# A change to a kernel

A Trainium2 kernel in raw Bass. Each change is traced through the code before it is run; then its result is given, and at the end why.

## The inputs

From the reference program:

~~~python
D_MODEL = 1024
BATCH = 1
SEQ = 256
DEPTH = 2
PLE_DIM = 256
GRID_W = 64
NA_HEADS = 8
NA_HEAD_DIM = 64
NA_ROWS = 8
NA_COLS = 16
NA_BAND = 2 * NA_COLS
NA_NCB = GRID_W // NA_COLS
NA_WIDTH = NA_HEADS * NA_HEAD_DIM
MLA_HEADS = 8
MLA_NOPE = 64
MLA_ROPE = 32
MLA_V = 64
MLA_Q_LORA = 768
MLA_KV_LORA = 256
MLA_WIDTH = MLA_HEADS * MLA_V
ROPE_THETA = 10000.0
Q_BLOCK = 128
N_IN = 3 * NA_WIDTH + MLA_Q_LORA + MLA_KV_LORA + MLA_ROPE + 2 * D_MODEL
D_FF = 2816
N_EXPERTS = 8
TOP_K = 2
D_FF_EXPERT = 3584
N_DENSE = (DEPTH + 1) // 2
N_MOE = DEPTH // 2
DEEPNORM_ALPHA = (2 * DEPTH) ** 0.25
DEEPNORM_BETA = (8 * DEPTH) ** -0.25
LN_EPS = 1e-5
RMS_EPS = 1e-6
MASK_VALUE = -1e30
DEPTH_2 = 1
HEAD_DIM = 64
N_HEADS_A = 4
N_HEADS_C = 4
N_HEADS_D = 4
CONV_CH = 4 * HEAD_DIM
CONV_K = 3
MIX_WIDTH = (N_HEADS_A + N_HEADS_C + N_HEADS_D) * HEAD_DIM + CONV_CH
N_GROUPS = MIX_WIDTH // HEAD_DIM
BLOCK = 128
CMP_LEN = 32
CMP_STRIDE = 16
CMP_HIDDEN = 256
SEL_BLOCK = 64
N_SELECT = 16
def setup_inputs(seed=0):
    out = dict(first_inputs(seed))
    for name, value in second_inputs(seed + 1).items():
        if name != "x":
            out[name + "_2"] = value
    return out
def setup_inputs(seed=0):
    import zlib
    import numpy as np
    out = dict(_drawn_inputs(seed))
    spreads = {}
    factors = {'b_gate': 8.0,
     'q_norm_g': 8.0,
     'w_uq': 2.714,
     'kv_norm_g': 8.0,
     'na_rpb': 8.0,
     'moe_b_router': 3.648,
     'b_gate_2': 8.0,
     'g_q_nsa_2': 8.0,
     'g_k_cmp_2': 8.0,
     'g_k_slc_2': 8.0,
     'g_k_win_2': 8.0,
     'pe_k_cmp_2': 7.783,
     'g_q_dil_2': 8.0,
     'g_k_dil_2': 8.0,
     'g_out_2': 3.729,
     'g_ffn_2': 4.663}
    for name, (base, spread) in spreads.items():
        noise = np.random.default_rng([zlib.crc32(name.encode()), seed]).standard_normal(out[name].shape)
        drawn = base * np.exp(spread * noise) if base else spread * noise
        out[name] = jnp.asarray(drawn.astype(out[name].dtype))
    for name, factor in factors.items():
        out[name] = (out[name] * factor).astype(out[name].dtype)
    return out
~~~

## The kernel

This version passes the check below. Parts that the changes do not touch are left out, as marked.

~~~python
from contextlib import ExitStack
import numpy as np
import concourse.bass as bass
from concourse import mybir
from concourse.alu_op_type import AluOpType as ALU
F32 = mybir.dt.float32
F32R = mybir.dt.float32r
I32 = mybir.dt.int32
U32 = mybir.dt.uint32
ACT = mybir.ActivationFunctionType
AX_X = mybir.AxisListType.X
P = 128
# ... lines 13 to 15 left out
DT = D // P
# ... lines 17 to 38 left out
EXPERTS, FFE = 8, 3584
FET = FFE // P
BIAS_ROWS = 6
A_H, C_H, D_H = 4, 4, 4
# ... lines 43 to 48 stand in the diff
for _n, _w in (("qa", 256), ("kca", 64), ("vca", 64), ("ksa", 64), ("vsa", 64), ("kwa", 64), ("vwa", 64),
               ("gta", 12), ("cvb", 256), ("cvc", 256), ("cvu", 256), ("qc", 256), ("kc", 256), ("vc", 256),
               ("qd", 256), ("kd", 256), ("vd", 256)):
    COL2[_n] = (_at, _w)
# ... lines 53 to 65 left out
def ffn_order(f_tiles):
    pairs, downs = f_tiles // 2, -(-f_tiles // 4)
# ... lines 68 to 98 left out
CONST_W = {"ident": 128, "ones": 128, "head_mean": 128, "before": 128, "from_here": 128,
# ... lines 100 to 116 left out
def shape_constants():
# ... lines 118 to 122 left out
    put("ones", 1.0)
# ... lines 124 to 162 left out
class Counts:
    def __init__(self):
        self.a = self.d = self.w = self.m = self.u = self.block = self.unit = self.pair = self.step = 0
def build(nc, t):
    with ExitStack() as ctx:
# ... lines 168 to 173 left out
        def sem(name):
            return ctx.enter_context(nc.semaphore(name))
# ... lines 176 to 200 left out
        def tiles(ap, n):
            return ap.rearrange("p (t s) -> p t s", t=n)
        def const(name):
            return consts[:, slice(*CONST_AT[name])]
# ... lines 205 to 221 left out
        in_x = [parts(name, "weight_ring", [P, DT, SEQ], SLOT * RING + 2048 * i) for i, name in enumerate(("layer_in_short", "layer_in_rest"))]
# ... lines 223 to 238 left out
        shorts = [parts(f"expert_short{i}", of, [P, 2048], first) for i, (of, first) in enumerate(
# ... lines 240 to 271 left out
        GROUP_A, GROUP_CONV, GROUP_STICK, GROUP_D = range(4)
# ... lines 273 to 283 left out
        dve_ps = [ctx.enter_context(nc.psum_tensor(f"dve_ps{i}", [P, 512], F32)) for i in range(2)]
        job_ps = [ctx.enter_context(nc.psum_tensor(f"job_ps{i}", [P, 512], F32)) for i in range(4)]
        score_ps, turn_ps, out_ps = job_ps[0:2], job_ps[2], job_ps[3]
        acc_ps = job_ps
        mix_ps = dve_ps + score_ps
        def acc(j):
            return acc_ps[j // 2][:, (j % 2) * SEQ:(j % 2 + 1) * SEQ]
# ... lines 291 to 297 left out
        down_used = sem("down_used")
# ... lines 299 to 336 left out
        cmp_swapped, keys_swapped = sem("cmp_swapped"), sem("keys_swapped")
        windows_ready, heads_normed, conv_step, conv_done = (
            sem("windows_ready"), sem("heads_normed"), sem("conv_step"), sem("conv_done"))
        mix_root_ready, gate_summed, gate_ready, merge_gates_ready = (
# ... lines 341 to 347 stand in the diff
        def halves(src):
            k, n = src.shape[1], src.shape[2]
            def dmas(slot):
                dst = slot[:, 0:k * n].rearrange("p (k n) -> p k n", k=k)
                h = k // 2
                return [(dst[:, 0:h, :], src[:, 0:h, :]), (dst[:, h:k, :], src[:, h:k, :])]
            return dmas
        def pair_block(w1, w3, p1, p3):
            def dmas(slot):
                return [(tiles(slot[:, i * 2048:(i + 1) * 2048], DT), panel(w, p * 256, (p + 1) * 256))
                        for i, (w, p) in enumerate(((w1, p1), (w3, p3)))]
            return dmas
        def two_panels(w, c0):
            def dmas(slot):
                return [(tiles(slot[:, i * 2048:(i + 1) * 2048], DT), panel(w, c0 + i * 256, c0 + (i + 1) * 256)) for i in range(2)]
            return dmas
        def split_panels(w, c0, c1):
            def dmas(slot):
                middle = c0 + 256
                return [(tiles(slot[:, 0:2048], DT), panel(w, c0, middle)),
                        (tiles(slot[:, 2048:2048 + DT * (c1 - middle)], DT), panel(w, middle, c1))]
            return dmas
        def down_block(w2, g, f_tiles):
            f1 = min(4 * g + 4, f_tiles)
            return halves(w2[4 * g * P:f1 * P, :].rearrange("(f p) n -> p f n", p=P))
        def ple_block(l):
            def dmas(slot):
                return [(tiles(slot[:, 0:2 * D], 2), panel(t["w_ple"][l], 0, D)),
# ... lines 376 to 378 left out
        def ffn_plan(w1, w3, w2, f_tiles):
            return [(pair_block(w1, w3, i, i), "AADD") if kind == "pair" else
                    (down_block(w2, i, f_tiles), "W" * (min(4, f_tiles - 4 * i) // 2)) for kind, i in ffn_order(f_tiles)]
        def lat_blocks(l):
            return [(0, 256), (256, 512), (512, 1024)] if l == 0 else [(0, 512), (512, 1024)]
        def ffn_units(f_tiles, n):
            a, d, w, units = n.a, n.d, n.w, []
            for i, (kind, g) in enumerate(ffn_order(f_tiles)):
# ... lines 387 to 389 left out
                else:
                    for c in range(min(4, f_tiles - 4 * g) // 2):
                        w += 1
                        units.append(("w2", n.block + i, c, 2 * g + c, (down_used, w)))
            return units
        def layer_plan(l):
            w = t["w_in"][l]
            out = [(halves(panel(w, COL_LAT + c0, COL_LAT + c1)), "D" * ((c1 - c0) // P)) for c0, c1 in lat_blocks(l)]
            out += [(two_panels(w, COL_Q), "AAAA"), (two_panels(w, COL_K), "DDDD"), (None, "AA"),
                    (halves(panel(w, COL_ROPE, COL_ROPE + P)), "D"), (two_panels(w, COL_V), "AA"),
                    (halves(panel(t["w_uq"][l], 0, 384)), "AAA"), (halves(panel(t["w_uq"][l], 384, 768)), "AAA"),
                    (halves(panel(t["w_ukv"][l], 0, 1024)), "D" * NOPE_TILES + "DAA"), (None, "D")]
            out += [(two_panels(w, COL_GATE + 512 * i), "AAAA") for i in range(4)]
            out += [(halves(panel(t["w_na_o"][l], 0, D)), "D" * DT), (halves(panel(t["w_mla_o"][l], 0, D)), "D" * DT)]
            out += [(halves(panel(t["w_out"][l], 512 * i, 512 * (i + 1))), "UU") for i in range(2)]
# ... lines 405 to 407 left out
            out += [(halves(panel(t["w_ple_gate"][l], 512 * i, 512 * (i + 1))), "AA") for i in range(2)]
# ... lines 409 to 411 left out
        def loads_of(plan):
            return sum(dmas is not None for dmas, _ in plan)
        plan = layer_plan(0)
        queries_at = [len(lat_blocks(0))]
        ffn_first = [loads_of(plan)]
        ple_block_at = [loads_of(plan) - 3]
        plan += ffn_plan(t["ffn_w1"][0], t["ffn_w3"][0], t["ffn_w2"][0], FT)
        queries_at.append(loads_of(plan) + len(lat_blocks(1)))
        plan += layer_plan(1)
        ple_block_at.append(loads_of(plan) - 3)
        router_at = len(plan) - 3
        plan += [(None, "D")]
        before_moe = loads_of(plan)
        plan += [(None, "A")]
        w = t["w_in_2"]
        in2_at = offsets({i: width for i, width in enumerate(IN2_WIDTHS)})[0]
        first_in2 = loads_of(plan)
        for i, what in enumerate(("DDAAA", "AA", "AA", "AAAA", "AA", "AA")):
            plan += [(halves(panel(w, *in2_at[i])) if i == 0 else split_panels(w, *in2_at[i]), what)]
        plan += [(None, "DDDD"), (halves(panel(t["w1_k_cmp"], 0, CMP_HID)), "A"), (halves(panel(t["w1_v_cmp"], 0, CMP_HID)), "A"),
                 (None, "DDAADDAAADAAA")]
        plan += [(halves(panel(t["w_out_2"], 512 * i, 512 * (i + 1))), "MM") for i in range(2)]
        ffn_first.append(loads_of(plan))
        plan += [(None, "A")] + ffn_plan(t["w_gate_2"], t["w_up_2"], t["w_down_2"], FFT2)
        blocks, n, tiles_before = [], Counts(), []
        for at, (dmas, what) in enumerate(plan):
            if dmas:
                tiles_before.append((n.a, n.d))
            n.a, n.d, n.w, n.m, n.u = [at + what.count(kind) for at, kind in zip((n.a, n.d, n.w, n.m, n.u), "ADWMU")]
            if at == router_at:
                x_tok_at = n.a
            if dmas:
                blocks.append((dmas, {"A": (act_tile_ready, n.a), "D": (dve_tile_ready, n.d),
                                      "W": (down_used, n.w), "M": (mix_ready, n.m), "U": (merged_unit_used, n.u)}[what[-1]]))
        total = n
# ... lines 447 to 484 left out
        def add_job(**job):
            jobs.append(dict(dict(keys=SEQ, bias=None, slope=0.0, times=None, vis=None, gate=None, add=False, normed=None, rope=None), **job))
# ... lines 487 to 499 left out
        for swapped in range(2):
            for h in range(A_H):
                window = (h + swapped) % 2
                add_job(kind="far", k=kk[rows(h), swapped, :], v=[(vw if window else vs)[:, i, :] for i in range(QT)],
                        bias=const2["dist"], gate=gate_of[:, :, h, 1 + window], add=swapped == 1,
# ... lines 505 to 509 left out
        for h in range(A_H):
            add_job(kind="far", k=k_cmp[rows(h), :], v=[v_cmp[0:N_CMP, :]], keys=N_CMP, bias=const2["dist_cmp"],
                    vis=const2["vis_cmp"], gate=gate_of[:, :, h, 0], add=True, normed=(heads_normed, 2), **into[h])
# ... lines 513 to 517 left out
        def _(sp):
            def load(i):
                dmas, _ = blocks[i]
                for dst, src in dmas(ring[:, i % RING, :]):
                    sp.dma_start(dst, src).then_inc(weights_here[i % RING], 16)
            def load_expert_block(e, b, base):
                kind, g = MOE_ORDER[b]
                for c in range(2):
                    half = slice(c * 2048, (c + 1) * 2048)
                    sp.dma_start(ring[:, moe_slot(b), half], t[f"moe_{kind}"][e][g][:, half]).then_inc(moe_here[b % SLOTS], 16)
            def load_experts(turn):
                base = EXPERTS * turn
                for b in range(SLOTS):
                    if turn == 0:
                        sp.wait_ge(*(in_units(LAYERS - 1)[-1][2] if b < 2 else blocks[before_moe - SLOTS + b][1]))
                    else:
                        sp.wait_ge(*moe_used(MOE_BLOCKS - SLOTS + b, base - 1))
                    load_expert_block(0, b, base)
                def rest(e):
                    for b in range(SLOTS, MOE_BLOCKS):
                        sp.wait_ge(*moe_used(b - SLOTS, e + base))
                        load_expert_block(e, b, base)
                with sp.Fori(0, EXPERTS - 1) as e:
                    rest(e)
                    for b in range(SLOTS):
                        sp.wait_ge(*moe_used(MOE_BLOCKS - SLOTS + b, e + base))
# ... lines 544 to 548 left out
            sp.dma_start(x[:, 0:h, :], x_rows_of[:, 0:h, :]).then_inc(x_here[0], 16)
            sp.dma_start(first, first_src).then_inc(first_weights, 16)
            sp.dma_start(x[:, h:DT, :], x_rows_of[:, h:DT, :]).then_inc(x_here[1], 16)
            for i in range(2):
                sp.dma_start(second[:, 2 * i:2 * i + 2, :], second_src[:, 2 * i:2 * i + 2, :]).then_inc(weights_here[0], 16)
            for i in range(1, before_moe):
                if i >= RING:
                    sp.wait_ge(*blocks[i - RING][1])
                load(i)
            load_experts(0)
            sp.wait_ge(overflow_ready, 1)
            more = sp.value_load(overflow[0:1, 0:1], min_val=0, max_val=1)
            with sp.If(more > 0):
                for turn in range(1, PASSES):
                    load_experts(turn)
                sp.wait_ge(*moe_used(MOE_BLOCKS - 1, PASSES * EXPERTS - 1))
            for i in range(before_moe, len(blocks)):
                if i < before_moe + RING:
                    sp.wait_ge(*moe_used(MOE_BLOCKS - RING + i - before_moe, EXPERTS - 1))
                else:
# ... lines 569 to 578 stand in the diff
                pool.dma_start(arena_bias[:, :], t["na_rpb"][l]).then_inc(bias_loaded, 16)
            def mask_bias(l):
                pool.wait_ge(bias_loaded, 16 * (l + 1))
                flat = arena_bias[:, :].rearrange("p (n c) -> p n c", c=GRID_W)
                mask = const("na_mask").unsqueeze(1).to_broadcast([P, NA_H * BIAS_ROWS, GRID_W])
                nc.gpsimd.tensor_tensor(flat, flat, mask, ALU.add).then_inc(bias_masked, 1)
# ... lines 585 to 647 left out
            def step(ins):
                nonlocal steps
                steps += 1
                ins.then_inc(conv_step, 1)
                pool.wait_ge(conv_step, steps)
            pool.wait_ge(act_tile_done, conv_inputs - 1)
            step(nc.gpsimd.memset(gu[:, :, 0:2], 0.0))
            step(nc.gpsimd.tensor_tensor(gu[:, :, 2:2 + SEQ], gu[:, :, 2:2 + SEQ], cvc, ALU.mult))
            cw = param("conv_w")
            for k in range(3):
# ... lines 658 to 660 left out
                step(m)
                if k:
                    step(nc.gpsimd.tensor_tensor(conv, conv, tap, ALU.add))
# ... lines 664 to 666 left out
        def _(pe):
# ... lines 668 to 686 left out
            def product(out, lhs, rhs, first=True, last=True, after=None):
                for k in range(len(lhs)):
                    if after:
                        pe.wait_ge(*after(k))
                    m = nc.tensor.matmul(out, lhs[k], rhs[k], start=first and k == 0, stop=last and k == len(lhs) - 1)
# ... lines 692 to 703 left out
            def norm_sum(matrix, src, after=None):
                product(act_bank()[:, 0:SEQ], [matrix] * len(src), src, after=after).then_inc(act_tile_ready, 1)
# ... lines 706 to 716 left out
            def attention(first, pairs, fill):
# ... lines 718 to 736 left out
                def turn(a):
# ... lines 738 to 741 left out
                    for kt in range(len(j["v"])):
                        ks = min(P, j["keys"])
                        for i in range(QT):
                            m = nc.tensor.transpose(turn_ps[0:ks, kt * SEQ + i * P:kt * SEQ + (i + 1) * P],
                                                    probs[:, a % 2, i, kt * P:kt * P + ks], const("ident"))
                    m.then_inc(probsT_ready, 1)
                def values(p):
# ... lines 749 to 753 left out
                    for i in range(tiles_k):
                        for b, j in enumerate(two):
# ... lines 756 to 768 left out
            def split_product(out, w, at, x_parts, after=None):
                short, rest = w
                for k in range(DT):
                    if after:
                        pe.wait_ge(*after(k))
                    for i, (a, x_part) in enumerate(((short, 0), (short, 1), (rest, 0))):
# ... lines 775 to 777 left out
            def residual_rows(l):
                pe.wait_ge(alpha_ready, l + 1)
                for b in range(4):
                    for j in range(4):
                        nc.tensor.matmul(acc_ps[b][:, j * P:(j + 1) * P], x[:, b % 2 * 4 + j, b // 2 * P:(b // 2 + 1) * P],
                                         alpha_ident, start=j == 0, stop=False, skip_group_check=True)
            def merged_rows(l, after):
                for u in range(4):
# ... lines 786 to 788 left out
                    for i in range(QT):
                        for k in range(4):
                            if u < 2 and i == 0:
                                pe.wait_ge(*after(4 * c + k))
                            for p, (a, w) in enumerate(((0, short), (1, short), (0, rest))):
                                m = nc.tensor.matmul(acc_ps[2 * i + u // 2][:, :], merged_parts[a][:, 4 * c + k, i * P:(i + 1) * P], w[:, k, :],
# ... lines 795 to 799 left out
            def ple_rows(l, after, beside=None):
                for i in range(4, 8):
# ... lines 802 to 806 left out
                    for r, bank in enumerate(banks):
                        for k in range(4):
                            if i < 6 and r == 0:
                                pe.wait_ge(*after(4 * c + k))
                            for p, (a, w) in enumerate(((0, short), (1, short), (0, rest))):
# ... lines 812 to 820 left out
            def turn_x(l):
                for i in range(QT):
                    for half in range(2):
                        bank = act_bank()
                        for k in range(4):
                            m = nc.tensor.transpose(bank[:, k * P:(k + 1) * P], x[:, 4 * half + k, i * P:(i + 1) * P], const("ident"))
                        m.then_inc(act_tile_ready, 1)
            def swiglu(f_tiles, after, by_rows=False):
                units = ffn_units(f_tiles, n)
                for u, (kind, block, c, pair, _) in enumerate(units):
# ... lines 831 to 833 left out
                    if kind == "w2":
                        pe.wait_ge(ffn_h_ready, n.pair + pair + 1)
                        short, rest = tiles(short, 2), tiles(rest, 2)
                        for b in range(4 if by_rows else 0):
                            r, half = slice(b // 2 * P, (b // 2 + 1) * P), slice(b % 2 * 512, (b % 2 + 1) * 512)
                            for k in range(2):
                                for i, (w, h) in enumerate(((short, 0), (short, 1), (rest, 0))):
                                    m = nc.tensor.matmul(acc_ps[b][:, :], ff_h[h][:, pair % 4, k, r], w[:, k, half],
                                                         start=(pair == k == i == 0), stop=(2 * pair + k == f_tiles - 1 and i == 2))
                            if 2 * pair + 2 == f_tiles and b < 3:
                                m.then_inc(acc_ready, 1)
                        for j in range(0 if by_rows else DT):
                            at = slice(j * P, (j + 1) * P)
                            for k in range(2):
                                for i, (w, h) in enumerate(((short, 0), (short, 1), (rest, 0))):
# ... lines 849 to 854 stand in the diff
                        short, rest = tiles(short, DT), tiles(rest, DT)
                        for j in range(2):
                            at = slice(j * P, (j + 1) * P)
                            bank = act_bank() if kind == "w1" else dve_bank()
                            m = split_product(bank[:, 0:SEQ], (short, rest), at, ff_x, after if u == j == 0 else None)
                            m.then_inc(act_tile_ready if kind == "w1" else dve_tile_ready, 1)
                n.block += len(ffn_order(f_tiles))
                n.unit += len(units)
                n.pair += f_tiles // 2
            def experts(turn):
                base = EXPERTS * turn
                def tokens(it, rows=x_rows):
                    for k in range(DT):
                        m = nc.tensor.transpose(job_ps[k // 4][:, (k % 4) * CAP:(k % 4 + 1) * CAP],
                                                rows[0:CAP, k * P:(k + 1) * P], const("ident"))
                    m.then_inc(x_rows_turned, 1)
                def up(it, kind, g, c):
# ... lines 872 to 880 left out
                    for k in range(4):
                        for i, (a, w) in enumerate(((x_hi, short), (x_hi, rest), (x_lo, short))):
# ... lines 883 to 885 left out
                def turn_h(it, g):
                    pe.wait_ge(moe_h_full, it * GROUPS_E + (g + 1))
                    for j in range(4):
                        m = nc.tensor.transpose(job_ps[2 + g % 2][:, j * CAP:(j + 1) * CAP], moe_h[0:CAP, j * P:(j + 1) * P],
                                                const("ident"))
                    m.then_inc(moe_h_turned, 1)
                def down(it, g, c):
# ... lines 893 to 900 left out
                    for k in range(2):
                        for i, (h, w) in enumerate(((h_hi, short), (h_hi, rest), (h_lo, short))):
# ... lines 903 to 923 left out
                def last_beside(u):
                    if u == PUT_TURNED:
                        pe.wait_ge(put_picked, turn + 1)
                        for i in range(QT):
                            m = nc.tensor.transpose(job_ps[0][0:CAP, i * P:(i + 1) * P], pick_gate[:, i, :], const("ident"))
# ... lines 929 to 950 left out
                for b in range(4):
                    if b < 2:
                        pe.wait_ge(last_y[b], turn + 1)
                    nc.tensor.matmul(acc_ps[b][:, :], put_gate[0:CAP, b // 2 * P:(b // 2 + 1) * P],
# ... lines 955 to 961 left out
            for l in range(LAYERS):
                xs = k_tiles(x)
                for i, (c0, c1) in enumerate(lat_blocks(l)):
# ... lines 965 to 981 left out
                norm_sum(const("ones"), k_tiles(z, QLT))
# ... lines 983 to 1005 left out
                nc.tensor.matmul(dve_bank()[:, :], const("turn"), q_rope, start=True, stop=True).then_inc(dve_tile_ready, 1)
# ... lines 1007 to 1060 left out
                        nc.tensor.matmul(bank[:, 0:8], const("before"), sel[:, 0, 0:EXPERTS], start=True, stop=True)
# ... lines 1062 to 1072 left out
            norm_sum(const("ones"), k_tiles(work), lambda k: (x_squared, k + 1))
            zs = k_tiles(z)
# ... lines 1075 to 1077 left out
            def two_tiles(bank, lhs, ready, after=None):
                for j in range(2):
                    m = product(bank[:, j * SEQ:(j + 1) * SEQ], [a[:, j * P:(j + 1) * P] for a in lhs], zs, after=None if j else after)
# ... lines 1081 to 1086 left out
            def head_mean_of(squares, count, ready=None):
# ... lines 1088 to 1090 left out
                nc.tensor.matmul(bank[:, 0:count], const("head_mean"), squares, start=True, stop=True)\
# ... lines 1092 to 1106 left out
            def split_rows(u):
                (short, rest), bank = in2_unit(u), act_bank()
                for i in range(QT):
                    for k in range(DT):
                        for p, (w, z_part) in enumerate(((short, 0), (short, 1), (rest, 0))):
# ... lines 1112 to 1115 left out
            product(dve_bank()[:, 0:SEQ], two_columns("ksa"), zs).then_inc(dve_tile_ready, 1)
            head_mean_of(sq_q, 512, (head_squares_ready, 1))
            product(act_bank()[:, 0:SEQ], two_columns("kca"), zs).then_inc(act_tile_ready, 1)
# ... lines 1119 to 1133 left out
            def stick_sums(pair):
                pe.wait_ge(stick_soft, pair + 1)
                for h in (2 * pair, 2 * pair + 1):
                    soft = work[:, 2 * h:2 * h + 2, :]
                    bank = dve_bank()
                    product(bank[:, 0:SEQ], [const("from_here"), const("ones")], k_tiles(soft, QT))
                    nc.tensor.matmul(bank[:, SEQ:2 * SEQ], const("from_here"), soft[:, 1, :], start=True, stop=True)\
# ... lines 1141 to 1159 left out
            def turn_hidden():
                pe.wait_ge(act_tile_done, n.a)
                for at in hid_at:
                    bank = act_bank()
                    for i in range(2):
                        m = nc.tensor.transpose(bank[:, i * N_CMP:(i + 1) * N_CMP], hid_rows[at, i * P:(i + 1) * P],
                                                const("ident")[at, at])
# ... lines 1167 to 1174 left out
            def mix(group, first_j):
                if not mix_w:
                    mix_w.extend([weights(DT, 512), weights(DT, 512)])
                first, last = group == GROUP_CONV, group == GROUP_A
                order = (GROUP_CONV, GROUP_STICK, GROUP_D, GROUP_A)
                for j in range(first_j, first_j + 4):
                    for i in range(2):
                        if j == first_j:
                            pe.wait_ge(group_normed, 2 * order.index(group) + i + 1)
                        k = 2 * group + i
                        m = nc.tensor.matmul(mix_ps[j // 2][:, j % 2 * SEQ:(j % 2 + 1) * SEQ], mix_w[j // 4][:, k, j % 4 * P:(j % 4 + 1) * P],
                                             work[:, k, :], start=first and i == 0 and j % 2 == 0, stop=last and i == 1,
                                             skip_group_check=True)
                    if last and j % 2:
                        m.then_inc(mix_ready, 1)
            def side(p):
                if p == 0:
                    split_tiles(0)
                    split_tiles(1)
                elif p == 1:
                    split_rows(2)
# ... lines 1196 to 1226 left out
            mix(GROUP_CONV, 4)
            head_mean_of(sq_grp[GROUP_A], 512, (group_squared, 4))
            mix(GROUP_STICK, 4)
# ... lines 1230 to 1236 stand in the diff
        def _(act):
            n = Counts()
            def ready():
# ... lines 1240 to 1246 left out
            def square(out, src, done, width=None):
                nc.scalar.activation(out, src, ACT.Square).then_inc(done, 1)
            def logs_and_exps():
                nc.scalar.preload_act_table_set("natural_log_exp_and_others")
            def inverse_root_of_sum(two, scale, eps, done):
                read(two[:, 0, :], ACT.Ln, bias=const(eps), scale=scale)
                act.wait_ge(act_tile_done, n.a)
                nc.scalar.activation(two[:, 1, :], two[:, 0, :], ACT.Exp, scale=-0.5).then_inc(done, 1)
            def rows_root(norm):
                for i in range(QT):
                    act.wait_ge(row_spread, QT * norm + i + 1)
                    nc.scalar.activation(row_log[:, i:i + 1], row_mean[:, 2 * i + 1:2 * i + 2], ACT.Ln, bias=const("ln_eps"))\
# ... lines 1259 to 1267 left out
            def inverse_root(out, **kw):
                read(out, ACT.Ln, bias=const("rms_eps")[kw.get("rows", slice(0, P)), :], **kw)
# ... lines 1270 to 1299 left out
            def swiglu(f_tiles, clear=False):
                for f in range(f_tiles):
# ... lines 1302 to 1323 left out
            def experts(turn):
# ... lines 1325 to 1332 left out
                def one(it, e, last):
                    for u in range(UNITS):
# ... lines 1335 to 1339 left out
                        if u == UNITS // 2 and not last:
                            load_rows(e + 1, turn)
                        if u == UNITS - 3 and not last:
# ... lines 1343 to 1346 left out
                        if u == UNITS - 1 and last:
# ... lines 1348 to 1375 left out
            for l in range(LAYERS):
# ... lines 1377 to 1407 left out
                nc.scalar.activation(alpha_ident, const("ident"), ACT.Copy, scale=ALPHA).then_inc(alpha_ready, 1)
# ... lines 1409 to 1472 left out
                for j in range(DT):
                    if l == 0:
                        normed_x(l, 2, j, act_ps + job_ps[0:2])
                    else:
                        act.wait_ge(x_ready, DT * (2 * LAYERS - 1) + j + 1)
                        square(work[:, j, :], x[:, j, :], x_squared)
# ... lines 1479 to 1494 left out
            square(flat(sq_q), dve_ps[d_tiles % 2][:, :], head_squares_ready)
            act.wait_ge(dve_tile_ready, d_tiles + 2)
            square(sq_kk, dve_ps[(d_tiles + 1) % 2][:, 0:SEQ], head_squares_ready)
# ... lines 1498 to 1506 left out
            def stick_logs(pair):
# ... lines 1508 to 1515 left out
                nc.scalar.activation(work[:, part, :], work[:, part, :], ACT.Ln, bias=const("one")).then_inc(stick_log, 1)
# ... lines 1517 to 1520 left out
            def square_group(group):
                square(sq_grp[group], grp[:, 2 * group:2 * group + 2, :], group_squared)
# ... lines 1523 to 1525 left out
            def side(p):
# ... lines 1527 to 1530 left out
                elif p == 1:
                    act.wait_ge(act_tile_done, n.a)
                    square(sq_qkd, qkd, head_squares_ready)
# ... lines 1534 to 1555 left out
                elif p == 5:
# ... lines 1557 to 1564 left out
                    square(sq_cmp, k_cmp, head_squares_ready)
# ... lines 1566 to 1575 left out
                    act.wait_ge(out_copied, LAYERS * layer_pairs + 6)
                    square_group(GROUP_D)
                    root_group(GROUP_D)
            attention(LAYERS * layer_pairs, hybrid_pairs, side)
# ... lines 1580 to 1588 stand in the diff
        @block.vector
        def _(dve):
            n = Counts()
# ... lines 1592 to 1597 left out
            def step(ins):
                n.step += 1
                ins.then_inc(dve_step, 1)
                dve.wait_ge(dve_step, n.step)
# ... lines 1602 to 1605 left out
            def row_spread_of(b, src):
                m = V.bn_stats(row_stats[:, 6 * b:6 * b + 6], src)
                if b % 2:
                    step(m)
# ... lines 1610 to 1615 left out
            def second_norm(l, summed):
                for b in range(4):
                    dve.wait_ge(*summed(b))
                    V.tensor_tensor(row_part(b), row_part(b), acc_ps[b][:, :], ALU.add).then_inc(z_ready, 1)
# ... lines 1620 to 1623 left out
            def first_norm(l):
                def bank(b):
                    return acc_ps[b][:, :]
# ... lines 1627 to 1650 left out
            def attention(first, pairs, between=None, fill=None):
                def maxima(a):
# ... lines 1653 to 1658 left out
                    if j["kind"] == "far":
                        if a == LAYERS * layer_jobs:
                            dve.wait_ge(const2_loaded, 32)
                        step(V.scalar_tensor_tensor(probs[:, b, :, 0:ks], j["bias"], -j["slope"],
                                                    tiles(bank[:, :], QT)[:, :, 0:ks], ALU.mult, ALU.add))
# ... lines 1664 to 1666 left out
                    if j["kind"] == "na":
                        if a % layer_jobs == 0:
                            dve.wait_ge(bias_masked, a // layer_jobs + 1)
                        for i in range(QT):
                            first = 2 * (QT - 1 - i)
                            m = V.tensor_tensor_reduce(probs[:, b, i, :], bank[:, i * SEQ:(i + 1) * SEQ],
                                                       j["bias"][:, first:first + SEQ // GRID_W, :], 1.0, MASKED,
                                                       ALU.add, ALU.max, rinv[:, b, i:i + 1])
                        step(m)
                    else:
                        step(V.tensor_reduce(rinv[:, b, :], src, AX_X, ALU.max))
                    V.tensor_scalar(neg_max[:, b, :], rinv[:, b, :], -1.0, None, ALU.mult).then_inc(max_ready, 1)
                def normalise(a):
# ... lines 1680 to 1682 left out
                    if j["times"] is not None:
                        for i in range(QT):
                            m = V.tensor_tensor_reduce(probs[:, b, i, :], probs[:, b, i, :], j["times"][:, i, :], 1.0, 0.0,
                                                       ALU.mult, ALU.add, sums[:, b, i:i + 1])
                        step(m)
                    step(V.reciprocal(rinv[:, b, :], sums[:, b, :]))
                    if j["gate"] is not None:
                        step(V.tensor_tensor(rinv[:, b, :], rinv[:, b, :], j["gate"], ALU.mult))
# ... lines 1691 to 1697 left out
                def output(p):
# ... lines 1699 to 1701 left out
                    if j["add"]:
                        dve.wait_ge(out_copied, p)
                        V.tensor_tensor(j["out"], j["out"], src, ALU.add).then_inc(out_copied, 1)
# ... lines 1705 to 1762 left out
            def swiglu(units):
                w_first = [sem_value for kind, _, _, pair, (_, sem_value) in units if kind == "w2" and pair == 0][0]
                for u, (kind, _, _, pair, _) in enumerate(units):
                    if kind == "w1":
                        n_act = 2
                    elif kind == "w3":
# ... lines 1769 to 1774 left out
                        if pair >= 4:
                            dve.wait_ge(down_used, w_first + pair - 4)
# ... lines 1777 to 1787 left out
            def router():
                bank = ready()
                V.tensor_tensor(logits, tiles(bank[:, 0:16], QT),
                                param("router_b").unsqueeze(1).to_broadcast([P, QT, 8]), ALU.add).then_inc(dve_tile_done, 1)
# ... lines 1792 to 1805 left out
                V.tensor_tensor(sel[:, :, :], onehot[:, 0], onehot[:, 1], ALU.add).then_inc(sel_ready, 1)
# ... lines 1807 to 1831 left out
            def experts(turn):
# ... lines 1833 to 1842 left out
                def last_rows(it, u):
# ... lines 1844 to 1851 left out
                    if u in ROWS_SUMMED:
# ... lines 1853 to 1855 left out
                        V.scalar_tensor_tensor(own, x_rows, g[:, i:i + 1], own, ALU.mult, ALU.add).then_inc(y_weighed, 1)
# ... lines 1857 to 1885 left out
            for l in range(LAYERS):
# ... lines 1887 to 1929 left out
                V.tensor_tensor(q_rope, q_rope, tmp[:, :, :], ALU.add).then_inc(dve_tile_done, 1)
# ... lines 1931 to 1933 left out
                V.tensor_tensor(k_rope, tmp[:, 1, :], tmp[:, 0, :], ALU.add).then_inc(dve_tile_done, 1)
# ... lines 1935 to 1949 left out
                for j in range(DT):
                    step(V.tensor_tensor(tmp[:, j % 2, :], ready()[:, 0:SEQ], gates[1][:, j, :], ALU.mult))
                    V.tensor_tensor(merged[:, j, :], merged[:, j, :], tmp[:, j % 2, :], ALU.add).then_inc(dve_tile_done, 1)
# ... lines 1953 to 2011 left out
                else:
# ... lines 2013 to 2015 left out
                    with dve.If(more > 0):
                        for turn in range(1, PASSES):
                            dve.wait_ge(y_summed, QT * turn)
                            for b in range(4):
                                dve.wait_ge(last_scattered, 4 * (turn - 1) + b + 1)
                                V.tensor_tensor(z[:, 2 * b:2 * b + 2, :], z[:, 2 * b:2 * b + 2, :], tiles(acc_ps[b][:, :], 2),
                                                ALU.add).then_inc(turn_added, 1)
                            dve.wait_ge(turn_added, 4 * turn)
                            V.tensor_scalar(last_place, last_place, -float(CAP), None, ALU.add).then_inc(place_moved, 1)
# ... lines 2025 to 2028 left out
                if l == 0:
                    second_norm(l, lambda b: (acc_ready, b + 2) if b < 3 else (down_used, n.w))
# ... lines 2031 to 2033 left out
            for j in range(DT):
# ... lines 2035 to 2037 left out
                V.tensor_scalar(x[:, j, :], (dve_ps + job_ps[0:2])[j // 2][:, j % 2 * SEQ:(j % 2 + 1) * SEQ], param("ln2_g")[:, at],
                                param("ln2_b")[:, at], ALU.mult, ALU.add).then_inc(x_ready, 1)
            V.tensor_scalar(g_q8[:, 0:1], param("g_q_nsa"), HD ** -0.5, None, ALU.mult)
            step(V.tensor_scalar(g_q8[:, 1:2], param("g_q_dil"), HD ** -0.5, None, ALU.mult))
# ... lines 2042 to 2072 left out
            V.tensor_tensor(gate_l, gta, param("b_gate_2").unsqueeze(1).to_broadcast([P, QT, 12]), ALU.add)\
                .then_inc(gate_summed, 1)
            def windows():
                dve.wait_ge(cmp_swapped, 32)
                for of_v, win, pe_name in ((0, win_k, "pe_k"), (1, win_v, "pe_v")):
                    for half, r in enumerate((lower, upper)):
                        src = cmp_in[:, (half + of_v) % 2, :]
                        for part in range(2):
                            a = src[r, part * 16:part * 16 + 16 * N_CMP].rearrange("p (n s) -> p s n", s=16)[:, half::2, :]
                            e = param(pe_name)[r, part * 8:part * 8 + 8].unsqueeze(2).to_broadcast([HD, 8, N_CMP])
                            m = V.tensor_tensor(win[r, part * 8:part * 8 + 8, :], a, e, ALU.add)
                    m.then_inc(windows_ready, 1)
            def stick_soft_of(pair):
                dve.wait_ge(stick_log, pair + 1)
                part = slice(4 * pair, 4 * pair + 4)
                V.scalar_tensor_tensor(work[:, part, :], z[:, part, :], 0.0, work[:, part, :], ALU.max, ALU.add)\
# ... lines 2089 to 2099 left out
            def between(p):
                if p == 0:
                    dve.wait_ge(gate_ready, 1)
                    step(V.tensor_scalar(gate_s, gate_s, 1.0, None, ALU.add))
                    step(V.reciprocal(gate_s, gate_s))
                elif p == 4:
                    for h in range(C_H):
                        V.tensor_tensor(z[:, 2 * h:2 * h + 2, :], tiles(ready()[:, :], 2), const2["past"], ALU.add)\
# ... lines 2108 to 2141 left out
            a_tiles[0] = total.a - FFT2 - 1
            at = counts(ffn_first[1])
            at.a += 1
            units = ffn_units(FFT2, at)
            split_w(units, 0)
# ... lines 2147 to 2157 stand in the diff
                if j < DT:
                    V.scalar_tensor_tensor(z[:, j, :], x[:, j, :], param("g_ffn")[:, j:j + 1], std[:, 1, :],
                                           ALU.mult, ALU.mult).then_inc(rms_ready, 1)
                if 1 <= j <= DT:
                    dve.wait_ge(rms_ready, DT + j)
                    V.tensor_copy(ff_x[0][:, j - 1, :], z[:, j - 1, :]).then_inc(ffn_x_short, 1)
                if j >= 2:
                    dve.wait_ge(ffn_x_short, DT * LAYERS + j - 1)
# ... lines 2166 to 2174 stand in the diff
    f = {k: np.asarray(v) for k, v in inputs.items()}
    def column(v):
        return v.reshape(-1, P).T
    def twice(v):
# ... lines 2179 to 2216 left out
    for name in ("w_in_2", "w1_k_cmp_2", "w1_v_cmp_2", "w_out_2", "w_gate_2", "w_up_2", "w_down_2"):
# ... lines 2218 to 2230 left out
~~~

## The check

Each version is built for the chip and then run in the instruction-level simulator with its race detector on. The run must end, and the outputs must be finite and agree with the reference within bounds. A version can fail by a data race, a semaphore race, a deadlock, NaN or inf, wrong values, a read of memory that it has not written, or a refusal by the build. The simulator fills memory that was never written with NaN and refuses most reads of bytes that still belong to an earlier tile. The race detector takes semaphore waits and drains, with what follows from them, as order. Queue order serves between TensorE's matmuls and transposes, except in the row-tile case below; on another engine it does not order a compute instruction's write after an earlier compute instruction's read, whatever the distance. It also counts as data races, when nothing orders them, two engines on one PSUM bank and 32-partition quadrant, reads included; two matmuls from different row tiles of one tiling mode into one bank and quadrant; and two Pool instructions in which different Q7 cores both read or both write the same 16 partitions, the cores being counted from each operand's start partition. A wait on an engine's compute instruction covers its earlier compute instructions. Most reads of SBUF or PSUM bytes last written under another tensor's name are refused, padding included.

## Change 1, to the kernel above

~~~diff
--- before.py
+++ after.py
@@ -43,6 +43,7 @@
 CMP_LEN, CMP_STRIDE = 32, 16
 N_CMP = (SEQ - CMP_LEN) // CMP_STRIDE + 1
 CMP_HID = 256
+LAST_STEPS = ((0, 2), (2, 4), (4, 6), (6, 7), (7, 8))
 FFT2 = 2816 // P
 COL2 = {}
 _at = 0
@@ -341,7 +342,8 @@
             sem("mix_root_ready"), sem("gate_summed"), sem("gate_ready"), sem("merge_gates_ready"))
         stick_log, stick_soft, stick_attn = sem("stick_log"), sem("stick_soft"), sem("stick_attn")
         group_normed, mix_ready, x_mixed = sem("group_normed"), sem("mix_ready"), sem("x_mixed")
-        x_mixed_squared = sem("x_mixed_squared")
+        x_mixed_squared, x_folded = sem("x_mixed_squared"), sem("x_folded")
+        last_sums = sem("last_sums")
         out_ready, out_stored = sem("out_ready"), sem("out_stored")
         def panel(w, c0, c1):
             return w[:, c0:c1].rearrange("(k p) n -> p k n", p=P)
@@ -569,10 +571,10 @@
                     sp.wait_ge(*blocks[i - RING][1])
                 load(i)
             out_rows = t["out"].rearrange("(k p) s -> p k s", p=P)
-            for b in range(4):
-                sp.wait_ge(out_ready, b + 1)
-                sp.dma_start(out_rows[:, 2 * b:2 * b + 2, :], x[:, 2 * b:2 * b + 2, :]).then_inc(out_stored, 16)
-            sp.wait_ge(out_stored, 16 * 4)
+            for i, (j0, j1) in enumerate(LAST_STEPS):
+                sp.wait_ge(out_ready, i + 1)
+                sp.dma_start(out_rows[:, j0:j1, :], x[:, j0:j1, :]).then_inc(out_stored, 16)
+            sp.wait_ge(out_stored, 16 * len(LAST_STEPS))
         @block.gpsimd
         def _(pool):
             def load_bias(l):
@@ -849,6 +851,8 @@
                                     m = nc.tensor.matmul(acc(j), w[:, k, at], ff_h[h][:, pair % 4, k, :],
                                                          start=(pair == k == i == 0 and j % 2 == 0),
                                                          stop=(2 * pair + k == f_tiles - 1 and i == 2), skip_group_check=True)
+                            if 2 * pair + 2 == f_tiles and j % 2 and j < DT - 1:
+                                m.then_inc(last_sums, 1)
                         m.then_inc(down_used, 1)
                         n.w += 1
                     else:
@@ -1230,7 +1234,8 @@
             mix(GROUP_D, 4)
             for first_j in (0, 4):
                 mix(GROUP_A, first_j)
-            norm_sum(const("ones"), zs, lambda k: (x_mixed_squared, k // 2 + 1))
+            mixed_squares = [(x_folded, 1), (x_mixed_squared, 3), (x_mixed_squared, 3), (x_mixed_squared, 4), (x_mixed_squared, 5)]
+            norm_sum(const("ones"), [zs[0]] + zs[4:], lambda k: mixed_squares[k])
             swiglu(FFT2, lambda k: (ffn_x_split, DT * LAYERS + k + 1))
             assert (n.a, n.d, n.w, n.block) == (total.a, total.d, total.w, len(blocks)), (n.a, n.d, total.a, total.d)
         @block.scalar
@@ -1580,9 +1585,9 @@
             act.wait_ge(out_copied, LAYERS * layer_pairs + hybrid_pairs)
             square_group(GROUP_A)
             root_group(GROUP_A)
-            for b in range(4):
-                act.wait_ge(x_mixed, b + 1)
-                square(z[:, 2 * b:2 * b + 2, :], x[:, 2 * b:2 * b + 2, :], x_mixed_squared)
+            for i, (j0, j1) in enumerate(LAST_STEPS):
+                act.wait_ge(x_mixed, i + 1)
+                square(z[:, j0:j1, :], x[:, j0:j1, :], x_mixed_squared)
             mix_root()
             swiglu(FFT2)
             assert n.a == total.a
@@ -2147,11 +2152,15 @@
             norm_group(3, GROUP_A)
             dve.wait_ge(group_normed, DT)
             split_w(units, 1)
-            for b in range(4):
-                dve.wait_ge(mix_ready, b + 1)
-                V.tensor_tensor(x[:, 2 * b:2 * b + 2, :], x[:, 2 * b:2 * b + 2, :], tiles(mix_ps[b][:, :], 2), ALU.add)\
+            for i, (j0, j1) in enumerate(LAST_STEPS):
+                dve.wait_ge(mix_ready, j0 // 2 + 1)
+                V.tensor_tensor(x[:, j0:j1, :], x[:, j0:j1, :], tiles(mix_ps[j0 // 2][:, :], 2)[:, j0 % 2:j0 % 2 + j1 - j0, :], ALU.add)\
                     .then_inc(x_mixed, 1)
-            dve.wait_ge(x_mixed, 4)
+                if i == 1:
+                    dve.wait_ge(x_mixed_squared, 2)
+                    step(V.tensor_tensor(z[:, 0:2, :], z[:, 0:2, :], z[:, 2:4, :], ALU.add))
+                    V.tensor_tensor(z[:, 0, :], z[:, 0, :], z[:, 1, :], ALU.add).then_inc(x_folded, 1)
+            dve.wait_ge(x_mixed, len(LAST_STEPS))
             act_tiles(1)
             dve.wait_ge(mix_root_ready, 2)
             for j in range(DT + 2):
@@ -2166,9 +2175,9 @@
                     V.tensor_tensor(ff_x[1][:, j - 2, :], z[:, j - 2, :], ff_x[0][:, j - 2, :], ALU.subtract)\
                         .then_inc(ffn_x_split, 1)
             swiglu(units)
-            dve.wait_ge(down_used, total.w)
-            for b in range(4):
-                V.tensor_tensor(x[:, 2 * b:2 * b + 2, :], x[:, 2 * b:2 * b + 2, :], tiles(acc_ps[b][:, :], 2), ALU.add)\
+            for i, (j0, j1) in enumerate(LAST_STEPS):
+                dve.wait_ge(*((last_sums, i + 1) if j0 < DT - 2 else (down_used, total.w)))
+                V.tensor_tensor(x[:, j0:j1, :], x[:, j0:j1, :], tiles(acc_ps[j0 // 2][:, :], 2)[:, j0 % 2:j0 % 2 + j1 - j0, :], ALU.add)\
                     .then_inc(out_ready, 1)
             assert n.d == total.d and a_tiles[0] == total.a, (n.d, total.d, a_tiles, total.a)
 def lay_out(inputs):
~~~

### Trace

1. The hunks, in order.
- `LAST_STEPS`: five ranges of the DT = 8 tiles: (0,2), (2,4), (4,6), (6,7), (7,8).
- New semaphores `x_folded` and `last_sums`.
- SP: five stores of `x`, waits on `out_ready` 1..5, final wait `out_stored` 80.
- PE `swiglu`: on the last pair, `last_sums` is incremented after j = 1, 3, 5.
- PE `norm_sum`: five operands, `zs[0]` and `zs[4:]`, with new waits.
- ACT: five squares of `x` into `z`, waits `x_mixed` 1..5.
- DVE: five adds from `mix_ps` into `x`, a fold of `z[0:4]` into `z[0]`, final wait `x_mixed` 5.
- DVE tail: five adds from `acc_ps`, waits on `last_sums` or `down_used`.

2. Does `last_sums` count only the final `swiglu`? PE calls `swiglu` for the dense layer 0 (the FT plan) and again for FFT2. The increment sits inside `for j in range(0 if by_rows else DT)`, so an earlier call without `by_rows` would pre-load the semaphore to 3. The layer-0 call is left out. The printed DVE line constrains it: `second_norm(l, lambda b: (acc_ready, b + 2) if b < 3 else (down_used, n.w))` under `if l == 0`, reading `acc_ps[b][:, :]` against `row_part(b)`. This matches the `by_rows` branch, `if 2 * pair + 2 == f_tiles and b < 3: m.then_inc(acc_ready, 1)`, three increments and then `down_used`. The experts use their own `up`/`down`. With layer 0 by rows, its j loop is `range(0)`, and `last_sums` is 0 until the last call.

3. Values of `last_sums`. FFT2 = 2816 // 128 = 22; pairs run 0..10, and `2 * pair + 2 == 22` holds for pair 10 only. `ffn_units` gives pair `2 * g + c`; g = 5 has `min(4, 22 - 20) // 2` = 1 unit, pair 10, once. The `if` is indented at the level of `for k`, so `m` is the k = 1, i = 2 matmul of that j, the one with `stop`. j = 1 gives 1, j = 3 gives 2, j = 5 gives 3. j = 7 is excluded by `j < DT - 1`, so its matmul carries only `down_used` and no instruction has two increments.

4. DVE tail by hand; `acc(j)` is `acc_ps[j // 2]`, half `j % 2`.
- i = 0: waits `last_sums` 1, reads `acc_ps[0]` slice 0:2. PE is past j = 1 and writes banks 1..3 only.
- i = 1: `last_sums` 2, `acc_ps[1]`. i = 2 (j0 = 4 < 6): `last_sums` 3, `acc_ps[2]`.
- i = 3 (j0 = 6): `down_used` at `total.w`, `acc_ps[3]` slice 0:1. i = 4 (j0 = 7): same wait, slice 1:2.
Could a later PE instruction touch banks 0..2 during these early reads? Accumulation stops at `2 * pair + k == f_tiles - 1`, pair 10 is the last w2 unit, its hidden tiles need every w1/w3 done (`ffn_h_ready`), and the program ends with the assert. The Trainium skill, "PSUM — Partial Sum Buffer", states that matmuls complete in program order and that guarding by bank suffices. Bank 3 is read only after all of PE is finished. The `x` ranges written are disjoint across trips.

5. Did the removed `dve.wait_ge(down_used, total.w)` cover anything else for trips 0..2? They write `x[:, 0:6]`. Earlier readers: ACT squares (ordered by `x_mixed_squared` → PE norm → `mix_root_ready`, waited on by DVE) and the DVE `scalar_tensor_tensor` with `rms_ready`, waited up to `DT + j` = 16 at j = 8. Both precede the tail.

6. SP stores. `out_ready` is incremented by five DVE adds, one engine, values 1..5 matching i + 1. Store i reads `x[:, j0:j1]`, which no later add writes. Five DMAs of 16 give 80, and the only wait is for the full 80. Shapes [128, 1, 256] match on both sides for the single tiles.

7. Mix adds. `mix_ready` is incremented `if last and j % 2`, at j = 1, 3, 5, 7, values 1..4. Waits `j0 // 2 + 1` are 1, 2, 3, 4, 4. Banks `mix_ps[0]`, [1], [2], [3], [3], with slices 0:2, 0:2, 0:2, 0:1, 1:2; all eight tiles are added once. Bank 3 is read only after its j = 7 matmul. `x_mixed` ends at 5, and the wait for 5 covers the later reads of `x`.

8. ACT squares. Trip i waits `x_mixed` i + 1 and reads the `x` range just written; DVE meanwhile writes other ranges. `x_mixed_squared` goes 1: z0-1, 2: z2-3, 3: z4-5, 4: z6, 5: z7. All in SBUF, no PSUM bank shared.

9. The fold. At i = 1 DVE waits `x_mixed_squared` 2, which needs `x_mixed` 2, already issued by the add just before; ACT reaches it after `root_group(GROUP_A)`, which precedes `norm_group(3, GROUP_A)` on DVE, so no cycle forms. `z[0:2] += z[2:4]` is wrapped in `step`, so the read in `z[0] += z[1]` is ordered. After both, z0 holds the sum of squares of tiles 0..3. Both inputs start at partition 0, and in-place `tensor_tensor` is exact overlap. ACT's writes of z4..z7 are disjoint from the fold. The `step` counter `n.step` is local to DVE and stays consistent.

10. The norm sum. Operands `[zs[0]] + zs[4:]` are z0, z4, z5, z6, z7; waits `x_folded` 1, then 3, 3, 4, 5, matching step 8. With `ones` as the stationary operand the result is the sum over all eight tiles. It still makes one `act_bank()` call and one `act_tile_ready` increment, so the asserts on `n.a` hold. The scale in `mix_root` is left out and is unchanged; the sum it receives is the same up to rounding order.

11. Overwrite of `z` afterwards. `scalar_tensor_tensor(z[:, j, :], ...)` follows `mix_root_ready` 2, which follows ACT's read of the norm tile, which follows the last matmul, which follows the wait on `x_folded`. That chain orders the fold's reads of z1..z3 and PE's reads before the writes. z1..z3 are no longer waited on by PE directly, but `x_folded` follows `x_mixed_squared` 2.

12. Operand type. If `zs` were a float32r view, the writer's type could matter to the build. The declarations of `z` and `k_tiles` are left out. The printed code writes `z` by the same plain name from DVE (`V.tensor_tensor(z[:, 2 * b:2 * b + 2, :], ...)`) and from ACT, so the new write adds no new name or type.

13. Semaphore count. Two are added; the full list is left out, so no total can be formed against the 256 on the core, of which some are reserved. This is an open point rather than a finding.

14. Weighing. No printed line shows a fault. The riskiest new access is the early read of `acc_ps[0..2]` while PE still writes later banks; it is closed by `m.then_inc(last_sums, 1)` on the stopping matmul of odd j, together with the layer-0 path being by rows, as `(acc_ready, b + 2)` indicates. The remaining risks are the semaphore budget and the unseen layer-0 call. The version is expected to pass.

Verdict before the run: it passes the check (chance of passing: 84 in 100).

### Result

The version passed the check.

## Why change 1 passed

A near version failed with a data race:

~~~text
PsumBankConflict: PSUM bank conflict (core 0): DVE READ(job_ps1) and the earlier PE WRITE(job_ps1) both use PSUM bank 5, partitions 0-31, and nothing orders them: the earlier instruction is PE instruction #8960 and engine DVE is only synchronized with PE instructions through #8958.
Prior Instruction I-9031 :  PE Matmult out=[dt.float32@job_ps1_set+256:[[512, 128], [1, 256]]] in=[dt.float32@work_set+256:[[2048, 128], [1, 256]], dt.float32@weight_ring_set+9088:[[28672, 128], [1, 128]]] start_tensor_calc=False stop_tensor_calc=True tile_size=(128, 128) tile_position=(0, 0)  update:S[mix_ready]++1
[cut]
~~~

From that version to this one (the hunks that bear on the fault; one other is left out):

~~~diff
--- before.py
+++ after.py
@@ -852,5 +852,5 @@
                                                          start=(pair == k == i == 0 and j % 2 == 0),
                                                          stop=(2 * pair + k == f_tiles - 1 and i == 2), skip_group_check=True)
-                            if 2 * pair + 2 == f_tiles and (j % 2 or j == DT - 2) and j < DT - 1:
+                            if 2 * pair + 2 == f_tiles and j % 2 and j < DT - 1:
                                 m.then_inc(last_sums, 1)
                         m.then_inc(down_used, 1)
@@ -1190,5 +1190,5 @@
                                              work[:, k, :], start=first and i == 0 and j % 2 == 0, stop=last and i == 1,
                                              skip_group_check=True)
-                    if last and (j % 2 or j == DT - 2):
+                    if last and j % 2:
                         m.then_inc(mix_ready, 1)
             def side(p):
@@ -2154,5 +2154,5 @@
             split_w(units, 1)
             for i, (j0, j1) in enumerate(LAST_STEPS):
-                dve.wait_ge(mix_ready, i + 1)
+                dve.wait_ge(mix_ready, j0 // 2 + 1)
                 V.tensor_tensor(x[:, j0:j1, :], x[:, j0:j1, :], tiles(mix_ps[j0 // 2][:, :], 2)[:, j0 % 2:j0 % 2 + j1 - j0, :], ALU.add)\
                     .then_inc(x_mixed, 1)
@@ -2177,5 +2177,5 @@
             swiglu(units)
             for i, (j0, j1) in enumerate(LAST_STEPS):
-                dve.wait_ge(*((last_sums, i + 1) if j1 < DT else (down_used, total.w)))
+                dve.wait_ge(*((last_sums, i + 1) if j0 < DT - 2 else (down_used, total.w)))
                 V.tensor_tensor(x[:, j0:j1, :], x[:, j0:j1, :], tiles(acc_ps[j0 // 2][:, :], 2)[:, j0 % 2:j0 % 2 + j1 - j0, :], ALU.add)\
                     .then_inc(out_ready, 1)
~~~

The rule comes from the Trainium skill, "PSUM — Partial Sum Buffer", and from the message: two engines may not use one bank and quadrant unordered, even at different columns.

The weak spot is the split `(6, 7), (7, 8)`. Tiles 6 and 7 share `mix_ps[3]`, which is `job_ps[1]`, because `mix_ps = dve_ps + score_ps` and `score_ps` is `job_ps[0:2]`. `if last and j % 2` increments `mix_ready` at j = 1, 3, 5, 7, and `dve.wait_ge(mix_ready, j0 // 2 + 1)` waits 1, 2, 3, 4, 4. Both half-bank reads therefore follow the j = 7 matmuls.

The near version also incremented at `j == DT - 2` and waited `i + 1`, so value 4 came from j = 6. Its message shows a PE write to `job_ps1_set+256`, the tile-7 half, updating `mix_ready`. That is #8960, with DVE synchronized only through #8958; the gap equals the two matmuls of j = 7. The message is cut before it prints the DVE read, but in that version the tile-6 add is the only printed DVE read of `job_ps[1]` between the waits for `mix_ready` 4 and 5.

The tail has the same shape on `acc_ps[3]`. `j0 < DT - 2` sends tiles 6 and 7 to `down_used`, while the near version's `j1 < DT` released tile 6 on `last_sums` 4. That conflict is likely but not run, since the message names only the mix. Behaviour on a chip is not run.

The trace in hindsight. Step 7 decided it: waits 1, 2, 3, 4, 4 against increments at j = 1, 3, 5, 7 keep bank 3 unread until its last matmul. Step 4 did the same for `acc_ps[3]`. Step 14 ranked the early `acc_ps[0..2]` reads riskiest, while the near version broke at the split of `mix_ps[3]`.

Steps 2, 9, 10 and 12 rested on left-out lines: the layer-0 `swiglu` call, `norm_group`, `mix_root` and the type of `zs`. The pass settles, for the build and simulator, the semaphore budget of step 13 and the operand type of step 12, and agrees with step 2's reading that layer 0 runs by rows.

To carry over. When a change makes PSUM evacuation finer than one bank, map each step to its bank and check that its wait value covers the last matmul into that bank, not merely the last matmul into the columns read, unless the later matmuls into the bank themselves wait for that read.
